# A change to a kernel

A Trainium2 kernel in Tile for eight cores. Each change is traced through the code before it is run; then its result is given, and at the end why.

## The reference

~~~python
import jax, jax.numpy as jnp
from jax import lax
import numpy as np
D_MODEL = 2048
BATCH = 1
SEQ = 256
DEPTH = 1
CHUNK = 64
Q_BLOCK = 128
MIX_WIDTH = D_MODEL
EPS = 1e-6
MLA_HEADS = 8
MLA_Q_LORA = 512
MLA_KV_LORA = 256
MLA_NOPE = 128
MLA_ROPE = 64
MLA_V = 128
ROPE_BASE = 10000.0
SB_HEADS = 8
SB_DIM = 64
FOX_HEADS = 8
FOX_DIM = 64
IN_SIZES = (MLA_Q_LORA, MLA_KV_LORA, MLA_ROPE, 3 * SB_HEADS * SB_DIM, 3 * FOX_HEADS * FOX_DIM, FOX_HEADS)
IN_WIDTH = MLA_Q_LORA + MLA_KV_LORA + MLA_ROPE + 3 * SB_HEADS * SB_DIM + 3 * FOX_HEADS * FOX_DIM + FOX_HEADS
OUT_SIZES = (MLA_HEADS * MLA_V, SB_HEADS * SB_DIM, FOX_HEADS * FOX_DIM)
D_FF = 4 * D_MODEL
kernel_name = 'hybrid_mla_stickbreak_fox_block'
def rms_norm(x, g):
    xf = x.astype(jnp.float32)
    y = xf * lax.rsqrt(jnp.mean(xf * xf, axis=-1, keepdims=True) + EPS)
    return (y * g.astype(jnp.float32)).astype(x.dtype)
def split_sizes(p, sizes):
    idx, acc = [], 0
    for s in sizes[:-1]:
        acc += s
        idx.append(acc)
    return jnp.split(p, idx, axis=-1)
def rope_tables(seq_len, dim):
    pos = jnp.arange(seq_len, dtype=jnp.float32)
    inv = ROPE_BASE ** (-jnp.arange(0, dim, 2, dtype=jnp.float32) / dim)
    ang = pos[:, None] * inv[None, :]
    return jnp.cos(ang), jnp.sin(ang)
def apply_rope(x, cos, sin):
    x1, x2 = jnp.split(x.astype(jnp.float32), 2, axis=-1)
    return jnp.concatenate([x1 * cos - x2 * sin, x2 * cos + x1 * sin], axis=-1).astype(x.dtype)
def head_rms_norm(o, g):
    B, S, H, d = o.shape
    return rms_norm(o, g.reshape(H, d)).reshape(B, S, H * d)
def mla_attention(q_nope, q_rope, k_nope, k_rope, v):
    S = q_nope.shape[1]
    scale = (MLA_NOPE + MLA_ROPE) ** -0.5
    outs = []
    for i in range(S // Q_BLOCK):
        q0, q1 = i * Q_BLOCK, (i + 1) * Q_BLOCK
        s = (jnp.einsum('bqhd,bkhd->bhqk', q_nope[:, q0:q1], k_nope[:, :q1])
             + jnp.einsum('bqhd,bkd->bhqk', q_rope[:, q0:q1], k_rope[:, :q1])).astype(jnp.float32) * scale
        t_pos = jnp.arange(q0, q1)[:, None]
        s_pos = jnp.arange(q1)[None, :]
        allowed = s_pos < (t_pos // CHUNK + 1) * CHUNK
        p = jax.nn.softmax(jnp.where(allowed, s, -jnp.inf), axis=-1)
        outs.append(jnp.einsum('bhqk,bkhd->bqhd', p.astype(v.dtype), v[:, :q1]))
    return jnp.concatenate(outs, axis=1)
def stick_breaking_attention(q, k, v):
    S, d = q.shape[1], q.shape[3]
    scale = d ** -0.5
    outs = []
    for i in range(S // Q_BLOCK):
        q0, q1 = i * Q_BLOCK, (i + 1) * Q_BLOCK
        z = jnp.einsum('bqhd,bkhd->bhqk', q[:, q0:q1], k[:, :q1]).astype(jnp.float32) * scale
        t_pos = jnp.arange(q0, q1)[:, None]
        s_pos = jnp.arange(q1)[None, :]
        strict = s_pos < t_pos
        log_keep = jnp.where(strict, jax.nn.log_sigmoid(-z), 0.0)
        log_stick = lax.cumsum(log_keep, axis=3, reverse=True) - log_keep
        a = jnp.where(strict, jnp.exp(jax.nn.log_sigmoid(z) + log_stick), 0.0)
        outs.append(jnp.einsum('bhqk,bkhd->bqhd', a.astype(v.dtype), v[:, :q1]))
    return jnp.concatenate(outs, axis=1)
def forgetting_attention(q, k, v, log_f):
    S, d = q.shape[1], q.shape[3]
    scale = d ** -0.5
    F = jnp.swapaxes(jnp.cumsum(log_f, axis=1), 1, 2)
    outs = []
    for i in range(S // Q_BLOCK):
        q0, q1 = i * Q_BLOCK, (i + 1) * Q_BLOCK
        s = jnp.einsum('bqhd,bkhd->bhqk', q[:, q0:q1], k[:, :q1]).astype(jnp.float32) * scale
        s = s + F[:, :, q0:q1, None] - F[:, :, None, :q1]
        t_pos = jnp.arange(q0, q1)[:, None]
        s_pos = jnp.arange(q1)[None, :]
        p = jax.nn.softmax(jnp.where(s_pos <= t_pos, s, -jnp.inf), axis=-1)
        outs.append(jnp.einsum('bhqk,bkhd->bqhd', p.astype(v.dtype), v[:, :q1]))
    return jnp.concatenate(outs, axis=1)
def setup_float32(seed: int = 0) -> dict:
    key = jax.random.key(0)
    ks = jax.random.split(key, 20)
    n = jax.random.normal
    f32 = jnp.float32
    L, D = DEPTH, D_MODEL
    return {
        'x': n(ks[0], (BATCH, SEQ, D), f32),
        'c': n(ks[1], (BATCH, D), f32),
        'w_ada': n(ks[2], (L, D, 6 * D), f32) * (0.5 * D ** -0.5),
        'b_ada': n(ks[3], (L, 6 * D), f32) * 0.01,
        'norm_mix': 1.0 + 0.02 * n(ks[4], (L, D), f32),
        'w_in': n(ks[5], (L, D, IN_WIDTH), f32) * D ** -0.5,
        'q_norm': 1.0 + 0.02 * n(ks[6], (L, MLA_Q_LORA), f32),
        'w_uq': n(ks[7], (L, MLA_Q_LORA, MLA_HEADS * (MLA_NOPE + MLA_ROPE)), f32) * MLA_Q_LORA ** -0.5,
        'kv_norm': 1.0 + 0.02 * n(ks[8], (L, MLA_KV_LORA), f32),
        'w_ukv': n(ks[9], (L, MLA_KV_LORA, MLA_HEADS * (MLA_NOPE + MLA_V)), f32) * MLA_KV_LORA ** -0.5,
        'b_forget': 0.1 * n(ks[10], (L, FOX_HEADS), f32),
        'out_norm': 1.0 + 0.02 * n(ks[11], (L, MIX_WIDTH), f32),
        'w_out': n(ks[12], (L, MIX_WIDTH, D), f32) * MIX_WIDTH ** -0.5,
        'norm_ffn': 1.0 + 0.02 * n(ks[13], (L, D), f32),
        'w_ff1': n(ks[14], (L, D, D_FF), f32) * D ** -0.5,
        'w_ff2': n(ks[15], (L, D_FF, D), f32) * D_FF ** -0.5,
        'final_norm': 1.0 + 0.02 * n(ks[16], (D,), f32),
    }
def reference_float32(x, c, w_ada, b_ada, norm_mix, w_in, q_norm, w_uq, kv_norm, w_ukv, b_forget,
              out_norm, w_out, norm_ffn, w_ff1, w_ff2, final_norm):
    B, S, _ = x.shape
    cos, sin = rope_tables(S, MLA_ROPE)
    c_act = jax.nn.silu(c)
    for l in range(DEPTH):
        mod = c_act @ w_ada[l] + b_ada[l]
        sh_a, sc_a, g_a, sh_m, sc_m, g_m = [m[:, None, :] for m in jnp.split(mod, 6, axis=-1)]
        h = rms_norm(x, norm_mix[l]) * (1.0 + sc_a) + sh_a
        p = h @ w_in[l]
        p_cq, p_ckv, p_kr, p_sb, p_fox, p_f = split_sizes(p, IN_SIZES)
        q = (rms_norm(p_cq, q_norm[l]) @ w_uq[l]).reshape(B, S, MLA_HEADS, MLA_NOPE + MLA_ROPE)
        kv = (rms_norm(p_ckv, kv_norm[l]) @ w_ukv[l]).reshape(B, S, MLA_HEADS, MLA_NOPE + MLA_V)
        q_nope = q[..., :MLA_NOPE]
        q_rope = apply_rope(q[..., MLA_NOPE:], cos[None, :, None, :], sin[None, :, None, :])
        k_nope, v_mla = kv[..., :MLA_NOPE], kv[..., MLA_NOPE:]
        k_rope = apply_rope(p_kr, cos[None], sin[None])
        o_mla = mla_attention(q_nope, q_rope, k_nope, k_rope, v_mla)
        q_sb, k_sb, v_sb = [t.reshape(B, S, SB_HEADS, SB_DIM) for t in jnp.split(p_sb, 3, axis=-1)]
        o_sb = stick_breaking_attention(q_sb, k_sb, v_sb)
        q_fx, k_fx, v_fx = [t.reshape(B, S, FOX_HEADS, FOX_DIM) for t in jnp.split(p_fox, 3, axis=-1)]
        log_f = jax.nn.log_sigmoid((p_f + b_forget[l]).astype(jnp.float32))
        o_fx = forgetting_attention(q_fx, k_fx, v_fx, log_f)
        g_mla, g_sb, g_fx = split_sizes(out_norm[l], OUT_SIZES)
        o = jnp.concatenate([head_rms_norm(o_mla, g_mla), head_rms_norm(o_sb, g_sb),
                             head_rms_norm(o_fx, g_fx)], axis=-1)
        x = x + g_a * (o @ w_out[l])
        h = rms_norm(x, norm_ffn[l]) * (1.0 + sc_m) + sh_m
        x = x + g_m * (jnp.square(jax.nn.relu(h @ w_ff1[l])) @ w_ff2[l])
    return rms_norm(x, final_norm)
_drawn_inputs = setup_float32
def setup_float32(seed=0):
    import zlib
    import numpy as np
    out = dict(_drawn_inputs(seed))
    spreads = {}
    factors = {'b_ada': 2.997,
     'norm_mix': 8.0,
     'q_norm': 8.0,
     'kv_norm': 8.0,
     'b_forget': 8.0,
     'out_norm': 21.845,
     'norm_ffn': 16.76,
     'final_norm': 24.563}
    for name, (base, spread) in spreads.items():
        noise = np.random.default_rng([zlib.crc32(name.encode()), seed]).standard_normal(out[name].shape)
        drawn = base * np.exp(spread * noise) if base else spread * noise
        out[name] = __import__('jax').numpy.asarray(drawn.astype(out[name].dtype))
    for name, factor in factors.items():
        out[name] = (out[name] * factor).astype(out[name].dtype)
    return out
def setup_inputs():
    return {k: jnp.asarray(v).astype(jnp.bfloat16) for k, v in setup_float32(0).items()}
def reference(**inputs):
    out = reference_float32(**{k: v.astype(jnp.float32) for k, v in inputs.items()})
    return jax.tree.map(lambda v: v.astype(jnp.bfloat16), out)
~~~

## The kernel

This version passes the check below. Parts that the changes do not touch are left out, as marked.

~~~python
from contextlib import ExitStack
import numpy as np
import concourse.bass as bass
import concourse.tile as tile
from concourse import mybir
CORES = ("core_a", "core_b", "hbm")
BF = mybir.dt.bfloat16
F16 = mybir.dt.float16
F32 = mybir.dt.float32
ACT = mybir.ActivationFunctionType
OP = mybir.AluOpType
AX = mybir.AxisListType
ET = mybir.EngineType
EPS = 1e-6
NEG = -1e30
def input_shard_spec():
    return {
        "w_uq": (None, None, CORES),
        "w_ukv": (None, None, CORES),
        "w_out": (None, None, CORES),
        "norm_mix": (None, CORES),
        "norm_ffn": (None, CORES),
        "w_ff1": (None, None, CORES),
        "w_ff2": (None, CORES, None),
        "final_norm": (CORES,),
        "b_forget": (None, CORES),
    }
def rope_table():
    pos = np.arange(256, dtype=np.float32)
    inv = np.float32(10000.0) ** (-np.arange(0, 64, 2, dtype=np.float32) / np.float32(64))
    ang = pos[:, None] * inv[None, :].astype(np.float32)
    c, s = np.cos(ang).T, np.sin(ang).T
    return np.concatenate([c, c, s, s], axis=0).astype(np.float16)
def gate_rows():
    m = np.zeros((8, 128), np.float16)
    m[np.arange(8), 120 + np.arange(8)] = 1.0
    return m
def kernel(tc: tile.TileContext, ins: dict, outs: list) -> None:
    nc = tc.nc
    out = outs[0]
    V, S, G, T = nc.vector, nc.scalar, nc.gpsimd, nc.tensor
    table = nc.inline_tensor(rope_table())
    gates = nc.inline_tensor(gate_rows())
    def mm(o, lhsT, rhs, start, stop):
        return T.matmul(o, lhsT, rhs, start=start, stop=stop, skip_group_check=True)
    with ExitStack() as late:
# ... lines 47 to 49 left out
        def sb(shape, dt, name):
            return sp.tile(shape, dt, name=name, tag=name)
        early = tc.sbuf_pool(name="early", bufs=1)
        ep = early.__enter__()
        def eb(shape, dt, name, tag=None, bufs=1):
            return ep.tile(shape, dt, name=name, tag=tag or name, bufs=bufs)
        def acc(name, shape=(128, 512), dt=F32):
            return pp.tile(list(shape), dt, name=name, tag="acc")
        def tmp(name, shape=(128, 512), dt=F32):
            return pp.tile(list(shape), dt, name=name, tag="tmp")
        S.preload_act_table_set("natural_log_exp_and_others")
        cb = sb([128, 16], BF, "cb")
        S.dma_start(out=cb[:], in_=ins["c"][0].rearrange("(p k) -> p k", k=16))
        wukv = sb([128, 2, 256], BF, "wukv")
        S.dma_start(out=wukv[:], in_=ins["w_ukv"][0].rearrange("(k p) n -> p k n", p=128))
# ... lines 65 to 69 left out
        def after(d, i):
            tc.add_manual_dep(d.ins, i.ins.name,
                              mybir.DependencyInfo(mybir.DependencyClass.Sync, mybir.DependencyReason.DATA),
                              reason="keeps the DMA queues free for an exchange")
        def ld(o, i, depth=4, hold=None):
            d = nc.sync.dma_start(out=o, in_=i)
            if len(chain) >= depth:
                after(d, chain[-depth])
            if hold is not None:
                after(d, hold)
            chain.append(d)
            return d
# ... lines 82 to 84 left out
        def ada_tile(blk):
            return eb([128, 16, 256], BF, f"wa{blk}", tag="wa", bufs=4)
        def ada_load(blk, k0=0, k1=16, step=4, **kw):
            for k in range(k0, k1, step):
                ld(wa[blk][:, k:min(k + step, k1), :], wada[:, k:min(k + step, k1), bass.ds(pid * 256 + blk * 2048, 256)], **kw)
# ... lines 90 to 94 left out
        S.dma_start(out=vr[0:2, :], in_=ins["norm_mix"][0].rearrange("(k p) -> k p", p=128))
# ... lines 96 to 110 left out
        wo = sb([128, 16, 256], BF, "wo")
        w1 = sb([128, 8, 2, 1024], BF, "w1")
        w1src = ins["w_ff1"][0].rearrange("(r j p) n -> p r j n", p=128, j=2)
        w2a = sb([128, 8, 1024], BF, "w2a")
        w2src = ins["w_ff2"][0].rearrange("(k p) n -> p k n", p=128)
        def w2_load(dst, n):
            for k in (0, 2, 4, 6):
                ld(dst[:, k:k + 2, (n % 2) * 512:(n % 2) * 512 + 512], w2src[:, k:k + 2, n * 512:(n + 1) * 512])
        def w3_load(j, hold):
            for r0 in (0, 4):
                ld(w3[:, j, r0:r0 + 4, :], win[:, j, r0:r0 + 4, bass.ds(pid * 384 + 832, 384)], hold=hold)
                hold = None
        def loads_attention(hold):
            ld(wuq[:, :, 0:192], ins["w_uq"][0].rearrange("(k p) n -> p k n", p=128), hold=hold)
            nc.sync.dma_start(out=cs[:], in_=table[:, :])
            wa[2] = ada_tile(2)
            ada_load(2, 0, 12)
        def wo_load(b, hold=None):
            if b:
                ld(wo[b * 64 - 64:b * 64, 8:16, :],
                   ins["w_out"][0, 512 + b * 512:1024 + b * 512, :].rearrange("(r p) n -> p r n", p=64), hold=hold)
                return
            for r0 in (0, 4):
                ld(wo[:, r0:r0 + 4, :], ins["w_out"][0, r0 * 128:r0 * 128 + 512, :].rearrange("(r p) n -> p r n", p=128))
        def loads_rest(hold):
            ada_load(2, 12, 16, hold=hold)
            wa[4] = ada_tile(4)
            ada_load(4)
            wo_load(0)
            wo_load(1)
            wo_load(2)
            wa[3] = ada_tile(3)
            ada_load(3, 0, 4)
        def w1_load(j, rs, hold=None):
            for r in rs:
                ld(w1[:, r, j, :], w1src[:, r, j, :], hold=hold)
                hold = None
        def loads_ffn(hold):
            w1_load(0, range(2, 8), hold)
            w1_load(1, range(8))
            w2_load(w2a, 0)
            w2_load(w2a, 1)
        def select(t, pat, base, mul, op, f):
            G.affine_select(out=t, in_=t, pattern=pat, compare_op=op, fill=f, base=base, channel_multiplier=mul)
        def const(shape, dt, name, fill, sel=()):
            t = sb(shape, dt, name)
            G.memset(t[:], fill)
            for a in sel:
                select(t[:], *a)
            return t
        a2s = sb([128, 8, 128], F16, "a2s")
        V.memset(a2s[:], 0.0)
        eps = sb([128, 1], F32, "eps")
        V.memset(eps[:], EPS)
        one1 = sb([128, 1], F32, "one1")
        V.memset(one1[:], 1.0)
        ones = sb([128, 128], BF, "ones")
        V.memset(ones[:], 1.0)
        ident = const([128, 128], BF, "ident", 1.0, [([[-1, 128]], 0, 1, OP.is_equal, 0.0)])
        ident16 = sb([128, 128], F16, "ident16")
        V.tensor_copy(ident16[:], ident[:])
        filler = a2s[:].rearrange("p s n -> p (s n)")[:, 0:256]
        ssx_all = sb([128, 8, 2], F32, "ssx_all")
# ... lines 174 to 178 left out
        oa_all = sb([128, 8, 256], BF, "oa_all")
        ss_all = sb([8, 2, 256], BF, "ss_all")
        rs_all = [sb([128, 8, 256], BF, f"rs_all{h}") for h in range(2)]
        ss3_all = [sb([128, 8, 3], F32, f"ss3_all{h}") for h in range(2)]
        yfin = [sb([128, 8, 258], BF, f"yfin{h}") for h in range(2)]
        y_all = [t[:, :, 0:257] for t in yfin]
        fin = [t[:, :, 0:256] for t in yfin]
        shm_all = sb([128, 8, 2], BF, "shm_all")
        shared = [shm_all, ssx_all, *h_all, pg, ssp_all, a2r, ob_all, oa_all, ss_all, *rs_all, *ss3_all, *yfin]
        with tc.collective(replica_groups=[list(range(8))], sems=24, shared_outs=[t[:] for t in shared]) as cc:
            sems = list(cc.sems)
            def send(dst, src, repeat=None, rearrange=None):
                sem = sems.pop(0)
                inc = cc.remote_dma_broadcast_einops(dst, src, remote_sem=sem, repeat=repeat, rearrange=rearrange)
                cc.wait_inc(sem, inc, acquire=[dst])
            GATHER = "R p f -> S p R f"
            SCATTER = "R p S f -> S p R f"
# ... lines 196 to 210 left out
            ce = sb([128, 16], F32, "ce")
            S.activation(ce[:], cb[:], ACT.Exp, scale=-1.0)
            V.tensor_scalar_add(ce[:], ce[:], 1.0)
            V.reciprocal(ce[:], ce[:])
            ca = sb([128, 16], F16, "ca")
            V.tensor_mul(ca[:], ce[:], cb[:])
            mps = acc("mps")
            def mod_steps(k0, k1):
                for k in range(k0, k1):
                    for j in range(4):
                        mm(mps[:, j:j + 1], wa[1 - j // 2][:, k, (j % 2) * 128:(j % 2) * 128 + 128], ca[:, k:k + 1],
                           k == 0 and j == 0, k == 15)
            mod_steps(0, 8)
            rx = sb([128, 2], F32, "rx")
            V.reduce_sum(rx[:], ssx_all[:].rearrange("p r t -> p t r"), axis=AX.X)
            S.activation(rx[:], rx[:], ACT.Ln, scale=1.0 / 2048, bias=eps[:])
            S.activation(rx[:], rx[:], ACT.Exp, scale=-0.5)
            S.dma_start(out=gr[0:4, :], in_=ins["q_norm"][0].rearrange("(k p) -> k p", p=128))
            S.dma_start(out=gr[4:6, :], in_=ins["kv_norm"][0].rearrange("(k p) -> k p", p=128))
# ... lines 230 to 237 left out
            for t in range(2):
                V.tensor_scalar(xs[:, t, :], xo[:, t, :], rx[:, t:t + 1], None, op0=OP.mult)
            xsp = tmp("xsp", (128, 1024), F16)
            for j in range(2):
                for t in range(2):
                    T.transpose(xsp[:, j * 256 + t * 128:j * 256 + (t + 1) * 128], xs[:, t, j * 128:(j + 1) * 128], ident16[:])
            xsT = sb([128, 2, 256], F16, "xsT")
            V.tensor_copy(xsT[:], xsp[:, 0:512].rearrange("p (j n) -> p j n", j=2))
            vtp = tmp("vtp", (128, 1024), BF)
            T.transpose(vtp[:, 0:14], vr[:], ident[0:14, 0:14])
            vc = sb([128, 14], F32, "vc")
            V.tensor_copy(vc[:], vtp[:, 0:14])
            def bcol(b):
                return vc[:, 2 + b:14:6]
# ... lines 252 to 261 left out
            def h_of(j):
                ho = sb([128, 256], F16, f"ho{j}")
                op = V.tensor_scalar(ho[:], xsT[:, j, :], modc[:, j:j + 1], modc[:, 2 + j:3 + j], op0=OP.mult, op1=OP.add)
                send(h_all[j][:], ho[:], repeat=GATHER)
                return op
            w3_load(0, h_of(0))
            w3_load(1, None)
            xop = tmp("xop", (128, 1024), BF)
            for j in range(2):
                for t in range(2):
                    T.transpose(xop[:, j * 256 + t * 128:j * 256 + (t + 1) * 128], xo[:, t, j * 128:(j + 1) * 128], ident[:])
            xoT = sb([128, 2, 256], F32, "xoT")
            V.tensor_copy(xoT[:], xop[:, 0:512].rearrange("p (j n) -> p j n", j=2))
# ... lines 275 to 283 left out
            G.memset(blk[64:128, 64:128], 1.0)
            ones8 = const([8, 128], BF, "ones8", 1.0)
            fones = const([128, 128], BF, "fones", 1.0)
            G.memset(fones[:, 0:64], 0.0)
# ... lines 288 to 294 left out
            vb = const([128, 4, 128], BF, "vb", 0.0)
            warm = tmp("warm")
            for i in range(15):
                mm(warm[:, 0:256], ident16[:], filler, i == 0, i == 14)
            KS = [(j, r) for j in range(2) for r in range(8)]
            pm = acc("pm")
            p3 = [acc(f"p3{i}") for i in range(3)]
            p3.append(tmp("p3b"))
            def pm_step(k):
                j, r = KS[k]
                mm(pm[:, 0:256], wm[:, j, r, :], h_all[j][:, r, :], k == 0, k == 15)
            def p3_step(k, i):
                j, r = KS[k]
                if i < 2:
                    mm(p3[i][:, 0:256], w3[:, j, r, i * 128:(i + 1) * 128], h_all[j][:, r, :], k == 0, k == 15)
                    return
                for t in range(2):
                    mm(p3[2 + t][:, 0:128], w3[:, j, r, 256:384], h_all[j][:, r, t * 128:(t + 1) * 128], k == 0, k == 15)
            for k in range(8):
                pm_step(k)
            vtg = tmp("vtg", (128, 1024), BF)
            T.transpose(vtg[:, 0:8], gr[:], ident[0:8, 0:8])
            gc = sb([128, 8], F32, "gc")
            V.tensor_copy(gc[:], vtg[:, 0:8])
# ... lines 319 to 333 left out
            for k in (4, 5, 6, 7, 8, 9):
                if k == 6:
                    sst = tmp("sst")
                    mm(sst[0:1, 0:256], ones[:, 0:1], sqp[:], True, True)
                    sso = sb([1, 2, 256], BF, "sso")
                    S.copy(sso[:, 0, :], sst[0:1, 0:256])
                    V.tensor_sub(sso[:, 1, :], sst[0:1, 0:256], sso[:, 0, :])
                    send(ssp_all[:], sso[:], repeat="R p a f -> S (R p) a f")
                for i in range(3):
                    p3_step(k, i)
            vtp2 = tmp("vtp2", (128, 1024), BF)
            T.transpose(vtp2[:, 0:4], vr2[:], ident[0:4, 0:4])
            vc2 = sb([128, 4], F32, "vc2")
            V.tensor_copy(vc2[:], vtp2[:, 0:4])
# ... lines 348 to 353 left out
            def put(eng, pid_e, i, half, t):
                src = p3[i][:, t * 128:(t + 1) * 128] if i < 2 else p3[2 + t][:, 0:128]
                rows = slice(64 * t, 64 * t + 64)
                dst = a2s[rows, bass.ds((pid_e * 6 + 2 * i + half) & 7, 1), :]
                op = (V.tensor_copy if eng is V else S.copy)(dst, src[64 * half:64 * half + 64, :].unsqueeze(1))
                for o, e, u in puts:
                    if e is not eng and u == t:
                        tc.declare_no_dep(op.ins, o.ins, reason="different slots")
                puts.append((op, eng, t))
                return op
# ... lines 364 to 373 left out
            TILES = ((0, 128), (128, 256))
            st = tmp("st")
            gt = acc("gt")
            rp = tmp("rp")
            kps = acc("kps")
            qps = acc("qps")
            vps = acc("vps")
            z = tmp("z")
            fs = tmp("fs")
            for t in range(2):
                mm(gt[:, t:t + 1], pg[:, 7, t * 128:(t + 1) * 128], gsel[:], t == 0, True)
# ... lines 385 to 389 left out
            rkb = sb([128, 256], F32, "rkb")
            S.activation(rkb[:], st[:, 256:512], ACT.Ln, scale=4096.0 / 256, bias=eps[:])
            S.activation(rkb[:], rkb[:], ACT.Exp, scale=-0.5)
            rk = sb([128, 256], F16, "rk")
            V.tensor_mul(rk[:], gt[:, 256:512], cs[:])
# ... lines 395 to 404 left out
            S.activation(fa[:], fx[:], ACT.Abs)
            S.activation(fa[:], fa[:], ACT.Exp, scale=-1.0)
            qnT = sb([128, 256], F16, "qnT")
            S.copy(qnT[:], qps[:, 0:256])
            S.activation(fa[:], fa[:], ACT.Ln, bias=one1[:])
            rkk = sb([128, 256], F16, "rkk")
            S.copy(rkk[:], st[:, 0:256])
            for t in range(2):
                for a in range(2):
# ... lines 414 to 416 left out
            rc = sb([128, 4], F32, "rc")
            S.activation(rc[:], gt[:, 8:12], ACT.Ln, scale=4096.0 / 256, bias=eps[:])
            S.activation(rc[:], rc[:], ACT.Exp, scale=-0.5)
            ms_ = tmp("msc")
            for t, (lo, n) in enumerate(TILES):
                mm(ms_[:, lo + n - 128:lo + n], ident[:], mchunk[:], t == 0, False)
            for t in range(2):
                mm(z[:, 256 * t:256 * t + 128], ident[:], mstrict[:], t == 0, False)
            for t, (lo, n) in enumerate(TILES):
                qs = slice(t * 128, (t + 1) * 128)
                mm(ms_[:, lo:lo + n], rq[:, qs], rkk[:, 0:n], False, False)
                mm(ms_[:, lo:lo + n], qnT[:, qs], knT[:, 0:n], False, True)
            def got(t, p, rows=slice(0, 128)):
                e = ((p + 2) >> 3, (p >> 2) + 1, (((p + 6) >> 3) & 1) + 2)[t % 3]
                return a2r[rows, bass.ds(e + 4 * (t // 3), 1), :].squeeze(1)
# ... lines 432 to 434 left out
            def kq(i, eng, p, parts=((0, 0), (0, 1), (1, 0), (1, 1))):
                for a, h in parts:
                    dst, t, c = ((k3, 3 * i + 1, 32.0), (q3, 3 * i, 16.0))[a]
                    eng.tensor_scalar(dst[i][:, h * 128:(h + 1) * 128], got(t, p, slice(64 * h, 64 * h + 64)), c, None,
                                      op0=OP.mult)
            lf = sb([128, 2], F32, "lf")
            V.scalar_tensor_tensor(out=lf[:], in0=fx[:], scalar=0.0, in1=fa[:], op0=OP.max, op1=OP.add)
            kq(0, V, pid_v, ((0, 0), (0, 1)))
            lfh = sb([128, 2, 2], F16, "lfh")
            V.tensor_copy(lfh[:, 0, :], lf[:])
            kq(0, V, pid_v, ((1, 0), (1, 1)))
            V.tensor_sub(lfh[:, 1, :], lf[:], lfh[:, 0, :])
            kq(1, G, pid_g)
            mm(z[:, 0:256], k3[0][0:64, 0:128], q3[0][0:64, :], False, False)
            mm(z[:, 256:384], k3[0][0:64, 128:256], q3[0][0:64, 128:256], False, False)
            for t, (lo, n) in enumerate(TILES):
                mm(fs[:, lo + n - 128:lo + n], ident[:], mcaus[:], t == 0, False)
            for i in range(2):
                f0, f1 = (lfh[:, i, t:t + 1].to_broadcast([128, 128]) for t in range(2))
                mm(fs[:, 0:128], f0, ptri[:, 0:128], False, False)
                mm(fs[:, 128:384], f0, ptri[:], False, False)
                mm(fs[:, 256:384], f1, ptri[:, 0:128], False, False)
            for t in range(2):
                for k in range(2):
                    mm(vps[:, t * 128:(t + 1) * 128], pg[:, 4 + k, t * 128:(t + 1) * 128], wukv[:, k, 128:256], k == 0 and t == 0, k == 1)
            qsc = sb([128, 2], F32, "qsc")
            V.tensor_scalar(qsc[:], rc[:, 0:4:2], float(4096 * 192.0 ** -0.5), None, op0=OP.mult)
            for i in range(2):
                G.tensor_copy(v3[i][:], got(3 * i + 2, pid_g))
            def sm_max(sc, scale, name):
                mx = sb([128, 2], F32, name + "mx")
                for t, (lo, n) in enumerate(TILES):
                    V.reduce_max(mx[:, t:t + 1], sc[:, lo:lo + n], axis=AX.X)
                if scale is None:
                    V.tensor_scalar(mx[:], mx[:], -1.0, None, op0=OP.mult)
                else:
                    V.scalar_tensor_tensor(out=mx[:], in0=mx[:], scalar=-1.0, in1=scale[:], op0=OP.mult, op1=OP.mult)
                return mx
            def sm_exp(sc, mx, scale, name):
                pb = sb([128, 384], BF, name + "pb")
                for t, (lo, n) in enumerate(TILES):
                    S.activation(pb[:, lo:lo + n], sc[:, lo:lo + n], ACT.Exp, bias=mx[:, t:t + 1],
                                 scale=1.0 if scale is None else scale[:, t:t + 1])
                return pb
            pts = tmp("pts", (128, 1024), BF)
            def sm_t(pb, lo, name):
                for i in range(3):
                    T.transpose(pts[:, lo + i * 128:lo + (i + 1) * 128], pb[:, i * 128:(i + 1) * 128], ident[:])
                pT = sb([128, 384], BF, name + "pT")
                V.tensor_copy(pT[:], pts[:, lo:lo + 384])
                return pT
            last_op = [None]
            def weigh(o, v, w, first, final):
                mm(o[:, 0:256], v(0), w[:, 0:256], first, False)
                mm(o[:, 128:256], v(1), w[:, 256:384], False, final)
            def head_sq(o, l, name):
                so = sb([128, 256], BF, name + "so")
                l2 = sb([128, 256], BF, name + "l2")
                if name == "m":
                    S.square(so[:], o[:, 0:256])
                S.activation(l2[:], l[:, 0:256], ACT.Square, scale=EPS ** 0.5)
                if name == "b":
                    S.square(so[:], o[:, 0:256])
                return so, l2
            def head_stat(o, so, l2, onesm):
                mm(o[:, 256:512], onesm[:], l2[:], False, False)
                mm(o[:, 256:512], onesm[:], so[:], False, True)
            def head_rsqrt(o, n, name, **kw):
                rn = sb([128, 256], F32, name + "rn")
                S.activation(rn[:], o[:, 256:512], ACT.Ln, scale=1.0 / n, **kw)
                return rn
            def head_norm(o, rn, gcol, name):
                S.activation(rn[:], rn[:], ACT.Exp, scale=-0.5)
                oT = sb([128, 256], BF, name + "oT")
                last_op[0] = V.scalar_tensor_tensor(out=oT[:], in0=o[:, 0:256], scalar=gcol, in1=rn[:], op0=OP.mult, op1=OP.mult)
                return oT
            mmx = sm_max(ms_, qsc, "m")
            vsc = sb([128, 4], F32, "vsc")
            V.tensor_scalar(vsc[:], rc[:], 64.0, None, op0=OP.mult)
            ze = sb([128, 384], F32, "ze")
            S.activation(ze[:], z[:, 0:384], ACT.Abs)
            mpb = sm_exp(ms_, mmx, qsc, "m")
            S.activation(ze[:], ze[:], ACT.Exp, scale=-1.0)
            S.activation(ze[:], ze[:], ACT.Ln, bias=one1[:])
            for t, (lo, n) in enumerate(TILES):
                mm(fs[:, lo:lo + n], q3[1][:, t * 128:(t + 1) * 128], k3[1][:, 0:n], False, True)
            vtok = acc("vtok", (128, 8, 64))
            for i in range(2):
                mm(vtok[:, 2 * i:2 * i + 2, :].rearrange("p t f -> p (t f)"), v3[i][:], ident16[:], i == 0, True)
            vm = sb([128, 2, 128], BF, "vm")
            for t in range(2):
                V.tensor_scalar(vm[:, t, :], vps[:, t * 128:(t + 1) * 128], vsc[:, 2 * t + 1:2 * t + 2], None, op0=OP.mult)
            fpb = sb([128, 384], BF, "fpb")
            def fpb_put(t):
                lo, n = TILES[t]
                S.activation(fpb[:, lo:lo + n], fs[:, lo:lo + n], ACT.Exp, bias=fmx[:, t:t + 1])
            mp2 = acc("mp2")
            def mod_cols(lo, w, mp2=mp2, k0=0, k1=16):
                for i in range(2):
                    for k in range(k0, k1):
                        mm(mp2[:, lo + i:lo + i + 1], w[:, k, i * 128:i * 128 + 128], ca[:, k:k + 1], False, k == 15)
            def busy(n, mp2=mp2, start=False):
                for i in range(n):
                    mm(mp2[:, 256:512], ident16[:], filler, start and i == 0, True)
            busy(1, start=True)
            mpT = sm_t(mpb, 0, "m")
            fmx = sm_max(fs, None, "f")
            def vb_put(i):
                V.tensor_scalar(vb[:, 2 * i:2 * i + 2, i * 64:i * 64 + 64], vtok[:, 2 * i:2 * i + 2, :], 64.0, None, op0=OP.mult)
            vb_put(0)
            spb = sb([128, 384], BF, "spb")
            V.scalar_tensor_tensor(out=spb[:], in0=z[:, 0:384], scalar=0.0, in1=ze[:], op0=OP.max, op1=OP.add)
            vb_put(1)
            busy(2)
            oa = acc("oa")
            ob = acc("ob")
            fsums = acc("fsums")
            busy(2)
            weigh(oa, lambda t: vm[:, t, :], mpT, True, True)
            weigh(ms_, lambda t: ones[:], mpT, True, True)
            sq_a = head_sq(oa, ms_, "m")
            fpb_put(0)
            fpb_put(1)
            mod_cols(2, wa[4], k1=8)
            head_stat(oa, *sq_a, ones)
            mm(z[:, 0:384], nrev[:], spb[:], False, False)
            mm(z[:, 128:256], nones[:], spb[:, 256:384], False, True)
            fpT = sm_t(fpb, 384, "f")
            rn_m = head_rsqrt(oa, 128, "m")
            ab = sb([128, 384], BF, "ab")
            S.activation(ab[:], z[:, 0:384], ACT.Exp)
            oaT = head_norm(oa, rn_m, vc2[:, 0:1], "m")
            send(oa_all[:], oaT[:], repeat=GATHER)
            ada_load(3, 4, 9, 5, hold=last_op[0])
            mod_cols(0, wa[2])
            weigh(fsums, lambda t: fones[:], fpT, True, True)
            weigh(ob, lambda t: vb[:, 2 + t, :], fpT, True, False)
            weigh(ob, lambda t: vb[:, t, :], ab, False, True)
            sq_b = head_sq(ob, fsums, "b")
            mod_cols(2, wa[4], k0=8)
            head_stat(ob, *sq_b, blk)
            ga = sb([128, 2], F32, "ga")
            V.tensor_add(ga[:], mp2[:, 0:2], bcol(2))
            am = sb([128, 2], F32, "am")
            V.scalar_tensor_tensor(out=am[:], in0=mp2[:, 2:4], scalar=1.0, in1=bcol(4), op0=OP.add, op1=OP.add)
            V.tensor_mul(am[:], am[:], vc2[:, 2:4])
            gaa = sb([128, 2], F32, "gaa")
            V.tensor_mul(gaa[:], ga[:], am[:])
            xoa = sb([128, 2, 256], F32, "xoa")
            for j in range(2):
                V.tensor_scalar(xoa[:, j, :], xoT[:, j, :], am[:, j:j + 1], None, op0=OP.mult)
            obT = head_norm(ob, head_rsqrt(ob, 64, "b", bias=epsb[:]), vc2[:, 1:2], "b")
            send(ob_all[:], obT[:], repeat=GATHER)
            ada_load(3, 9, 16, 4, hold=last_op[0])
            w1_load(0, range(1))
            for n in (0, 512):
                ld(w1[:, 1, 0, n:n + 512], w1src[:, 1, 0, n:n + 512])
            mp4 = tmp("mp4")
            busy(8, mp4, True)
            yj = [sb([128, 256], BF, f"yj{j}") for j in range(2)]
            shm = sb([128, 2], BF, "shm")
            xp = [acc(f"xp{j}") for j in range(2)]
            for j in range(2):
                for r in range(8):
                    mm(xp[j][:, 0:256], wo[:, r, j * 128:(j + 1) * 128], oa_all[:, r, :], r == 0, False)
            x2T = sb([128, 2, 256], F32, "x2T")
            sq2 = sb([128, 2, 256], BF, "sq2")
            x2h = sb([128, 2, 2, 256], BF, "x2h")
            x2 = sb([128, 2, 256], F32, "x2")
            def xp_b(j, rs):
                for r in rs:
                    mm(xp[j][:, 0:256], wo[:, 8 + r, j * 128:(j + 1) * 128], ob_all[:, r, :], False, r == 7)
            def y_of(j, lo=0, hi=256):
                V.scalar_tensor_tensor(out=yj[j][:, lo:hi], in0=xp[j][:, lo:hi], scalar=gaa[:, j:j + 1],
                                       in1=xoa[:, j, lo:hi], op0=OP.mult, op1=OP.add)
                send(y_all[j][:, :, lo:hi], yj[j][:, lo:hi], repeat=GATHER)
            def x2_of(j):
                V.scalar_tensor_tensor(out=x2T[:, j, :], in0=xp[j][:, 0:256], scalar=ga[:, j:j + 1], in1=xoT[:, j, :],
                                       op0=OP.mult, op1=OP.add)
                S.copy(x2h[:, 0, j, :], x2T[:, j, :])
                S.square(sq2[:, j, :], x2T[:, j, :])
            def x2_low(j):
                V.tensor_sub(x2h[:, 1, j, :], x2T[:, j, :], x2h[:, 0, j, :])
            xp_b(0, range(8))
            y_of(0, 0, 128)
            x2_of(0)
            y_of(0, 128, 256)
            mod_cols(0, wa[3], mp4, 0, 12)
            xp_b(1, range(3))
            mod_cols(0, wa[3], mp4, 12, 16)
            loads_ffn(V.tensor_add(shm[:], mp4[:, 0:2], bcol(3)))
            x2_low(0)
            send(shm_all[:], shm[:], repeat=GATHER)
            for i in range(2):
                G.tensor_copy(y_all[i][:, :, 256:257], shm_all[:, :, i:i + 1])
            xp_b(1, range(3, 8))
            y_of(1)
            x2p = acc("x2p")
            for t in range(2):
                for a in range(2):
                    mm(x2p[:, t * 128:(t + 1) * 128], x2h[:, a, 0, t * 128:(t + 1) * 128], ident[:], t + a == 0, a == 1)
            S.copy(x2[:, :, 0:128], x2p[:, 0:256].rearrange("p (t n) -> p t n", t=2))
            busy(3, mp4)
            x2_of(1)
            x2_low(1)
            early.__exit__(None, None, None)
            lp = late.enter_context(tc.sbuf_pool(name="late", bufs=1, reuse_waits="tile"))
            cur = [16448 + 8192]
            def lb(shape, dt, name, off=None):
                if off is None:
                    off = cur[0]
                    cur[0] += (int(np.prod(shape[1:])) * (4 if dt == F32 else 2) + 63) // 64 * 64
                return lp.tile(shape, dt, name=name, tag=name, offset=off)
            w2b = lb([128, 8, 1024], BF, "w2b", 0)
            wa[5] = lb([128, 16, 256], BF, "wa5", 16448)
            w2_load(w2b, 2)
            w2_load(w2b, 3)
            fnb = lb([128, 256], BF, "fnb")
            ld(fnb[:], ins["final_norm"][:].unsqueeze(0).to_broadcast([128, 256]))
            ada_load(5, 0, 8)
            ada_load(5, 8, 16)
            x3 = [lb([128, 256], F32, f"x3{h}") for h in range(2)]
            yf = [lb([128, 256], BF, f"yf{h}") for h in range(2)]
            j3 = [lb([128, 256], BF, f"j3{h}") for h in range(2)]
            uT = lb([128, 8, 256], BF, "uT")
            part = [lb([128, 8, 256], BF, f"part{h}") for h in range(2)]
            up = [(acc if f < 4 else tmp)(f"up{f}") for f in range(8)]
            def ff1(j, rs, fs_):
                for r in rs:
                    for f in fs_:
                        mm(up[f][:, 0:257], w1[:, r, j, f * 128:(f + 1) * 128], y_all[j][:, r, :], j + r == 0, (j, r) == (1, 7))
            F = range(8)
            for lo, hi in ((0, 128), (128, 257)):
                for r in range(2):
                    for f in F:
                        mm(up[f][:, lo:hi], w1[:, r, 0, f * 128:(f + 1) * 128], y_all[0][:, r, lo:hi], r + lo == 0, False)
            ssr = sb([1, 2, 256], BF, "ssr")
            for t in range(2):
                cols = slice(t * 128, (t + 1) * 128)
                for j in range(2):
                    mm(up[6 + t][0:1, 257:385], ones[:, 0:1], sq2[:, j, cols], False, j == 1)
                V.tensor_copy(ssr[:, 0, cols], up[6 + t][0:1, 257:385])
                V.tensor_sub(ssr[:, 1, cols], up[6 + t][0:1, 257:385], ssr[:, 0, cols])
            send(ss_all[:], ssr[:], repeat="R p a f -> S (R p) a f")
            for t in range(2):
                u = up[4 + t][:, 257:385]
                for a in range(2):
                    mm(u, x2h[:, a, 1, t * 128:(t + 1) * 128], ident[:], False, a == 1)
                S.copy(x2[:, t, 128:256], u)
            ff1(0, range(2, 8), F)
            rfb = sb([128, 2, 128], F32, "rfb")
            for i in range(2):
                for a in range(2):
                    mm(up[4 + i][:, 257:385], ones8[:], ss_all[:, a, i * 128:(i + 1) * 128], False, a == 1)
            for i in range(2):
                S.activation(rfb[:, i, :], up[4 + i][:, 257:385], ACT.Ln, scale=1.0 / 2048, bias=eps[:])
            S.activation(rfb[:], rfb[:], ACT.Exp, scale=-0.5)
            rfb = rfb[:].rearrange("p i n -> p (i n)")
            ff1(1, range(4), F)
            bf = sb([128, 8], F32, "bf")
            uts = {}
            uts_ = [lb([128, 256], F32, f"ut{i}") for i in range(8)]
            def square(f):
                u = uts[f][:]
                if f in (0, 2, 4):
                    G.tensor_mul(uT[:, f, :], u, u)
                elif f in (3, 6):
                    S.square(uT[:, f, :], u)
                else:
                    V.tensor_mul(uT[:, f, :], u, u)
            for f in range(8):
                ff1(1, range(4, 8), [f])
                ut = uts_[f % 4]
                V.tensor_mul(ut[:], up[f][:, 0:256], rfb)
                V.tensor_copy(bf[:, f:f + 1], up[f][:, 256:257])
                uts[f] = uts_[4 + f % 4]
                S.activation(uts[f][:], ut[:], ACT.Relu, bias=bf[:, f:f + 1])
                if f > 1:
                    square(f - 2)
            square(6)
            square(7)
            gmb = uts_[0]
            def ff2_rows(n):
                w, c = (w2a, w2b)[n // 2], (n % 2) * 512
                fp = acc(f"fp0{n}")
                for k in range(8):
                    mm(fp[:], uT[:, k, 0:128], w[:, k, c:c + 512], k == 0, k == 7)
                src = fp[:].rearrange("p (s n) -> p s n", s=2)
                V.tensor_copy(part[0][:, 2 * n:2 * n + 1, :], src[:, 0:1, :])
                S.copy(part[0][:, 2 * n + 1:2 * n + 2, :], src[:, 1:2, :])
            PIECES = (slice(0, 64), slice(64, 128), slice(128, 208), slice(208, 256))
            def ff2_cols(q, halves=(0, 1)):
                cols = PIECES[q]
                for half in halves:
                    fp = (acc, tmp)[half](f"fp1{q}{half}", (128, 4, 128))
                    fp = fp[:, 0:4, 0:cols.stop - cols.start]
                    for k in range(8):
                        mm(fp, uT[:, k, 128:256], (w2a, w2b)[half][:, k, :].rearrange("p (d n) -> p d n", d=4)[:, :, cols],
                           k == 0, k == 7)
                    (S.copy if half else V.tensor_copy)(part[1][:, 4 * half:4 * half + 4, cols], fp)
            ss3 = [sb([128, 3], F32, f"ss3{h}") for h in range(2)]
            def finish_x(h, rd, cols, i):
                V.tensor_mul(x3[h][:, cols], rd, gmb[:, cols])
                V.tensor_add(x3[h][:, cols], x3[h][:, cols], x2[:, h, cols])
                if i == 2:
                    V.scalar_tensor_tensor(out=j3[h][:, cols], in0=x3[h][:, cols], scalar=1.0, in1=x3[h][:, cols], op0=OP.mult,
                                           op1=OP.mult, accum_out=ss3[h][:, i:i + 1])
                else:
                    S.activation(j3[h][:, cols], x3[h][:, cols], ACT.Square, accum_out=ss3[h][:, i:i + 1])
                V.tensor_mul(yf[h][:, cols], x3[h][:, cols], fnb[:, cols])
            def s3_of(h):
                s3 = sb([128, 1], F32, f"s3{h}")
                V.reduce_sum(s3[:], ss3_all[h][:], axis=AX.XY)
                S.activation(s3[:], s3[:], ACT.Ln, scale=1.0 / 2048, bias=eps[:])
                S.activation(s3[:], s3[:], ACT.Exp, scale=-0.5)
                return s3
            def scale_out(h, r0, r1, s3, q, eng=V):
                if eng is S:
                    S.mul(part[h][:, r0:r1, :], fin[h][:, r0:r1, :], s3[:])
                else:
                    V.tensor_scalar(part[h][:, r0:r1, :], fin[h][:, r0:r1, :], s3[:], None, op0=OP.mult)
                q.dma_start(out=out[0, h * 128:(h + 1) * 128, r0 * 256:r1 * 256],
                            in_=part[h][:, r0:r1, :].rearrange("p r n -> p (r n)"))
            for n in range(4):
                ff2_rows(n)
            send(rs_all[0][:], part[0][:], rearrange=SCATTER)
            ff2_cols(0)
            ff2_cols(1)
            send(rs_all[1][:, :, 0:128], part[1][:, :, 0:128], rearrange=SCATTER)
            rd0 = uts_[5]
            V.reduce_sum(rd0[:], rs_all[0][:].rearrange("p r f -> p f r"), axis=AX.X)
            gmp = acc("gmp")
            for i in range(2):
                for k in range(16):
                    mm(gmp[:, i:i + 1], wa[5][:, k, i * 128:i * 128 + 128], ca[:, k:k + 1], i + k == 0, k == 15)
            gmc = sb([128, 2], F16, "gmc")
            for i in range(2):
                S.activation(gmc[:, i:i + 1], gmp[:, i:i + 1], ACT.Identity, bias=vc[:, 7 + 6 * i:8 + 6 * i])
            rd1 = uts_[6]
            V.reduce_sum(rd1[:, 0:128], rs_all[1][:, :, 0:128].rearrange("p r f -> p f r"), axis=AX.X)
            ff2_cols(2, (0,))
            for i in range(2):
                mm(gmp[:, 256 + i * 128:384 + i * 128], gmc[:, i:i + 1].to_broadcast([128, 128]), ident16[:], False, True)
            S.copy(gmb[:], gmp[:, 256:512])
            ff2_cols(2, (1,))
            send(rs_all[1][:, :, 128:208], part[1][:, :, 128:208], rearrange=SCATTER)
            V.memset(ss3[0][:, 1:3], 0.0)
            finish_x(0, rd0[:], slice(0, 256), 0)
            send(ss3_all[0][:], ss3[0][:], repeat=GATHER)
            send(fin[0][:, :, 0:128], yf[0][:, 0:128], repeat=GATHER)
            ff2_cols(3)
            send(rs_all[1][:, :, 208:256], part[1][:, :, 208:256], rearrange=SCATTER)
            send(fin[0][:, :, 128:256], yf[0][:, 128:256], repeat=GATHER)
            finish_x(1, rd1[:, 0:128], slice(0, 128), 0)
            send(fin[1][:, :, 0:128], yf[1][:, 0:128], repeat=GATHER)
            def finish_last(i, cols):
                rd = (acc, tmp, acc)[i](f"rd1{i}")
                for r in range(8):
                    mm(rd[:, cols], ident[:], rs_all[1][:, r, cols], r == 0, r == 7)
                finish_x(1, rd[:, cols], cols, i)
            s30 = s3_of(0)
            finish_last(1, slice(128, 208))
            send(fin[1][:, :, 128:208], yf[1][:, 128:208], repeat=GATHER)
            finish_last(2, slice(208, 256))
            send(ss3_all[1][:], ss3[1][:], repeat=GATHER)
            send(fin[1][:, :, 208:256], yf[1][:, 208:256], repeat=GATHER)
            for r0, r1, eng in ((0, 1, S), (1, 3, V), (3, 5, S), (5, 8, V)):
                scale_out(0, r0, r1, s30, nc.sync, eng)
            s31 = s3_of(1)
            for i, (r0, r1) in enumerate(((0, 1), (1, 3), (3, 5), (5, 7), (7, 8))):
                scale_out(1, r0, r1, s31, nc.sync if i % 2 else S)
~~~

## The check

Each version is built for the chip and then run in the instruction-level simulator with its race detector on. The run must end, and the outputs must be finite and agree with the reference within bounds. A version can fail by a data race, a semaphore race, a deadlock, NaN or inf, wrong values, a read of memory that it has not written, or a refusal by the build. The simulator fills memory that was never written with NaN and refuses most reads of bytes that still belong to an earlier tile. Tile gives a tile its slot at its first write; tiles of one tag take their slots in the order in which the code first writes them, while other ready work may be reordered; a deadlock over slots is found when the kernel is built.

## Change 1, to the kernel above

~~~diff
--- before.py
+++ after.py
@@ -629,12 +629,14 @@
                 G.tensor_copy(y_all[i][:, :, 256:257], shm_all[:, :, i:i + 1])
             xp_b(1, range(3, 8))
             y_of(1)
-            x2p = acc("x2p")
-            for t in range(2):
-                for a in range(2):
-                    mm(x2p[:, t * 128:(t + 1) * 128], x2h[:, a, 0, t * 128:(t + 1) * 128], ident[:], t + a == 0, a == 1)
-            S.copy(x2[:, :, 0:128], x2p[:, 0:256].rearrange("p (t n) -> p t n", t=2))
-            busy(3, mp4)
+            up = [(acc if f < 4 else tmp)(f"up{f}") for f in range(8)]
+            def x2_back(j):
+                for t in range(2):
+                    u = up[4 - 2 * j + t][:, 257:385]
+                    for a in range(2):
+                        mm(u, x2h[:, a, j, t * 128:(t + 1) * 128], ident[:], j + a == 0, a == 1)
+                    S.copy(x2[:, t, j * 128:(j + 1) * 128], u)
+            x2_back(0)
             x2_of(1)
             x2_low(1)
             early.__exit__(None, None, None)
@@ -658,36 +660,33 @@
             j3 = [lb([128, 256], BF, f"j3{h}") for h in range(2)]
             uT = lb([128, 8, 256], BF, "uT")
             part = [lb([128, 8, 256], BF, f"part{h}") for h in range(2)]
-            up = [(acc if f < 4 else tmp)(f"up{f}") for f in range(8)]
             def ff1(j, rs, fs_):
                 for r in rs:
                     for f in fs_:
                         mm(up[f][:, 0:257], w1[:, r, j, f * 128:(f + 1) * 128], y_all[j][:, r, :], j + r == 0, (j, r) == (1, 7))
             F = range(8)
             for lo, hi in ((0, 128), (128, 257)):
-                for r in range(2):
-                    for f in F:
-                        mm(up[f][:, lo:hi], w1[:, r, 0, f * 128:(f + 1) * 128], y_all[0][:, r, lo:hi], r + lo == 0, False)
+                for fs_ in ((0, 1, 2, 4, 5, 6, 7), (3,)):
+                    for r in range(2):
+                        for f in fs_:
+                            mm(up[f][:, lo:hi], w1[:, r, 0, f * 128:(f + 1) * 128], y_all[0][:, r, lo:hi],
+                               r + lo == 0 and f not in (4, 5), False)
             ssr = sb([1, 2, 256], BF, "ssr")
             for t in range(2):
                 cols = slice(t * 128, (t + 1) * 128)
                 for j in range(2):
-                    mm(up[6 + t][0:1, 257:385], ones[:, 0:1], sq2[:, j, cols], False, j == 1)
-                V.tensor_copy(ssr[:, 0, cols], up[6 + t][0:1, 257:385])
-                V.tensor_sub(ssr[:, 1, cols], up[6 + t][0:1, 257:385], ssr[:, 0, cols])
+                    mm(up[t][0:1, 257:385], ones[:, 0:1], sq2[:, j, cols], False, j == 1)
+                V.tensor_copy(ssr[:, 0, cols], up[t][0:1, 257:385])
+                V.tensor_sub(ssr[:, 1, cols], up[t][0:1, 257:385], ssr[:, 0, cols])
             send(ss_all[:], ssr[:], repeat="R p a f -> S (R p) a f")
-            for t in range(2):
-                u = up[4 + t][:, 257:385]
-                for a in range(2):
-                    mm(u, x2h[:, a, 1, t * 128:(t + 1) * 128], ident[:], False, a == 1)
-                S.copy(x2[:, t, 128:256], u)
+            x2_back(1)
             ff1(0, range(2, 8), F)
             rfb = sb([128, 2, 128], F32, "rfb")
             for i in range(2):
                 for a in range(2):
-                    mm(up[4 + i][:, 257:385], ones8[:], ss_all[:, a, i * 128:(i + 1) * 128], False, a == 1)
+                    mm(up[6 + i][:, 257:385], ones8[:], ss_all[:, a, i * 128:(i + 1) * 128], False, a == 1)
             for i in range(2):
-                S.activation(rfb[:, i, :], up[4 + i][:, 257:385], ACT.Ln, scale=1.0 / 2048, bias=eps[:])
+                S.activation(rfb[:, i, :], up[6 + i][:, 257:385], ACT.Ln, scale=1.0 / 2048, bias=eps[:])
             S.activation(rfb[:], rfb[:], ACT.Exp, scale=-0.5)
             rfb = rfb[:].rearrange("p i n -> p (i n)")
             ff1(1, range(4), F)
~~~

### Trace

1. The diff, in order.
 - Hunk 1a: tile `x2p` (tag acc) and its merged copy go, and so does `busy(3, mp4)`.
 - Hunk 1b: the `up` list is created earlier (up0-3 on tag acc, up4-7 on tag tmp).
 - Hunk 1c: `x2_back(j)` is new. It transposes x2h of half j into columns 257:385 of `up[4 - 2 * j + t]`, and S copies to `x2[:, t, j*128:...]`. `x2_back(0)` is called before `x2_of(1)`.
 - Hunk 2a: the old creation of `up` goes.
 - Hunk 2b: the first ff1 loops run f = 0,1,2,4,5,6,7 and then f = 3; start is off for f = 4, 5.
 - Hunk 2c: the sums of squares move from up6/7 to up0/1.
 - Hunk 2d: the second half of x2 moves from up4/5 to up2/3 through `x2_back(1)`.
 - Hunk 2e: the rfb broadcast moves from up4/5 to up6/7.

2. Removal of `x2p` and of `busy(3, mp4)`. `x2p` has no other reader in the printed lines. `busy` writes mp4 columns 256:512, while the only read of mp4 is `V.tensor_add(shm[:], mp4[:, 0:2], bcol(3))`. The removed matmuls carried no data, so mp4 simply frees after shm. That closes it.

3. Does `x2_back(0)` fill x2 as before? j = 0: t = 0 uses up[4], t = 1 uses up[5]. The matmul takes `x2h[:, a, 0, t*128:...]` as lhsT and ident as rhs, so the product is the transpose in fp32. Start is `j + a == 0`, so a = 0 clears the bank and writes, and a = 1 adds the low part. The copy goes to `x2[:, t, 0:128]`, a [128,128] destination for a [128,128] source on S, which may read PSUM. x2h[:, 0, 0] comes from `x2_of(0)` and x2h[:, 1, 0] from `x2_low(0)`, both earlier in the code. The bytes have writers before the read.

4. Are the accumulation bits of up4/up5 right without start in ff1? The start matmul in columns 257:385 clears has_written for the whole 2 KiB bank over all four quadrants (output is 128 partitions); the Trainium skill on PSUM states this bank × quadrant clearing. Bits then stand at 257:385 only. First trip lo = 0, r = 0, f = 4: start is False, bits of 0:128 are clear, so it overwrites. r = 1: adds. lo = 128, r = 0: columns 128:257 clear, overwrite; r = 1 adds. Later `ff1(0, range(2, 8), F)` has j + r >= 2, so no start clears again, and `ff1(1, ...)` has j + r >= 1. Column 257 is not touched by 0:257. The accumulation is sound if the start comes first in the queue.

5. Could the start matmul of `x2_back(0)` be placed after an ff1 matmul on up4, clearing its partial sums? Both access one bank of one tile, and Tile's dependency tracking is by bank, with queue order for two TensorE instructions in code order. The same dependence carries the start at columns 0:128 ahead of the 128:257 matmuls in every up tile. Moreover the tile's first write in the code is the start matmul. It closes on bank-level tracking.

6. up0-3 and up6-7: start is `r + lo == 0 and f not in (4, 5)`, so at lo = 0, r = 0 each gets exactly one start. For f = 3 this runs in the second `fs_` pass, still r = 0 then r = 1 within lo = 0, before lo = 128. Each f sees r = 0,1 once per lo; none is missed or doubled (7 + 1 = 8).

7. Sums of squares in up0/up1. t = 0: `up[0][0:1, 257:385]`, start False, bits there clear from step 6, so j = 0 overwrites and j = 1 adds. V reads row 0, columns 257:385; no other write reaches those columns in up0/up1. sq2[:, 1] is written by `x2_of(1)` before. This closes.

8. `x2_back(1)`: index 4 - 2 + t gives up[2], up[3]. j + a is 1 then 2, so no start; bits of 257:385 are clear after the ff1 start; a = 0 overwrites, a = 1 adds. Were start set here it would ruin ff1 sums; it is not. x2h[:, 0, 1] and x2h[:, 1, 1] come from `x2_of(1)` and `x2_low(1)`. Destination `x2[:, t, 128:256]`, as in the removed block.

9. rfb in up6/up7, columns 257:385: are there leftovers to accumulate on? The squares moved to up0/1 and x2 to up2-5, so these columns have clear bits; a = 0 overwrites, a = 1 adds the residual row. In the earlier code they went on top of x2 in up4/5, a small offset against a sum over 2048 squares. The new values are the cleaner ones. The reads by S name the same `up[6 + i]`.

10. Slots. The bufs of the PSUM pool are in left-out lines, but eight up tiles live at once and eight banks imply four per tag. acc first writes: xp0, xp1, up0, up1, up2, up3, in code order. up0 and up1 can take banks of ob and fsums or the earlier tiles; up2 can need xp0, whose last reader is `x2_of(0)`; up3 can need xp1, whose readers are `y_of(1)` and `x2_of(1)`. Does `x2_of(1)` wait on up3? It needs xp1, ga, xoT on V, and on S its copy follows the copies of `x2_back(0)`, which need only up4/up5. No cycle, and f = 3 is written last for this reason.

11. tmp order: up4, up5, up6, up7. The earlier tmp tiles z, fs, msc, pts all have their last reads in the attention part, and mp4 in the shm add, all ahead in the code and independent of up. The matmuls wait for them without being waited on. No cycle here either.

12. Engine conflicts: S reads up4/5 while ff1 writes other columns of the same bank, V reads up0/1, S reads up2/3. Each is a pair of two engines on one tile, which Tile serializes by bank.

13. Weighing: no fault found. The riskiest new access is the unstarted ff1 write into up4/5, closed by `j + a == 0` in `x2_back(0)` clearing the bank beforehand. The forecast is that the version passes, with residual risk in the unseen pool lines.

Verdict before the run: it passes the check (chance of passing: 90 in 100).

### Result

The version passed the check.

## Why change 1 passed

A near version gave wrong values:

~~~text
AssertionError: relative error 4.226722e-02 > 2e-2
assert 0.042267222454436995 < 0.02
~~~

From that version to this one:

~~~diff
--- before.py
+++ after.py
@@ -633,5 +633,5 @@
             def x2_back(j):
                 for t in range(2):
-                    u = up[4 + t][:, 257:385]
+                    u = up[4 - 2 * j + t][:, 257:385]
                     for a in range(2):
                         mm(u, x2h[:, a, j, t * 128:(t + 1) * 128], ident[:], j + a == 0, a == 1)
@@ -676,7 +676,7 @@
                 cols = slice(t * 128, (t + 1) * 128)
                 for j in range(2):
-                    mm(up[6 + t][0:1, 257:385], ones[:, 0:1], sq2[:, j, cols], False, j == 1)
-                V.tensor_copy(ssr[:, 0, cols], up[6 + t][0:1, 257:385])
-                V.tensor_sub(ssr[:, 1, cols], up[6 + t][0:1, 257:385], ssr[:, 0, cols])
+                    mm(up[t][0:1, 257:385], ones[:, 0:1], sq2[:, j, cols], False, j == 1)
+                V.tensor_copy(ssr[:, 0, cols], up[t][0:1, 257:385])
+                V.tensor_sub(ssr[:, 1, cols], up[t][0:1, 257:385], ssr[:, 0, cols])
             send(ss_all[:], ssr[:], repeat="R p a f -> S (R p) a f")
             x2_back(1)
@@ -685,7 +685,7 @@
             for i in range(2):
                 for a in range(2):
-                    mm(up[4 + i][:, 257:385], ones8[:], ss_all[:, a, i * 128:(i + 1) * 128], False, a == 1)
+                    mm(up[6 + i][:, 257:385], ones8[:], ss_all[:, a, i * 128:(i + 1) * 128], False, a == 1)
             for i in range(2):
-                S.activation(rfb[:, i, :], up[4 + i][:, 257:385], ACT.Ln, scale=1.0 / 2048, bias=eps[:])
+                S.activation(rfb[:, i, :], up[6 + i][:, 257:385], ACT.Ln, scale=1.0 / 2048, bias=eps[:])
             S.activation(rfb[:], rfb[:], ACT.Exp, scale=-0.5)
             rfb = rfb[:].rearrange("p i n -> p (i n)")
~~~

The version holds because the second half of x2 lands where no has_written bit stands. In `x2_back(0)` the flag `j + a == 0` clears the banks of `up[4]` and `up[5]` and sets bits in columns 257:385. The ff1 matmuls for f = 4 and 5 carry no start, so those bits stay set. `x2_back(1)` also has no start, since j + a is 1, then 2. With `up[4 - 2 * j + t]` it goes to `up[2]` and `up[3]`, whose only start was ff1's at columns 0:128. Columns 257:385 are clear there, so a = 0 overwrites and a = 1 adds the low part.

The near version had `up[4 + t]` for both halves. Its second pass met set bits and added the second half to the first, and `S.copy` wrote that sum to `x2[:, t, 128:256]`. The values stay finite, which fits the message: relative error 4.226722e-02 against 2e-2. The near version also kept the rfb broadcast in `up[4 + i]`, where its unstarted matmuls added to that same sum; the kernel before the change did so on top of the second half alone and passed. How the error divides between the two is not run.

The deciding rule is on the Trainium skill's PSUM page: a matmul without the start flag adds where the bit is set and overwrites where it is clear. In the kernel before the change, the first half had its own tile `x2p`, so `up[4 + t]` was clear there for the second half.

On a chip. No chip run of this version is shown, and a pass in the simulator leaves that open.

The trace in hindsight. Step 8 decided it, with step 4 on the bits: "bits of 257:385 are clear after the ff1 start; a = 0 overwrites, a = 1 adds". The near version breaks that, and with it step 9, since its rfb broadcast meets set bits in `up[4]` and `up[5]`.

Step 10 is false at "xp0, whose last reader is `x2_of(0)`": `y_of(0, 128, 256)` stands after `x2_of(0)` and reads xp[0] too. The finding of no cycle survives, since that read does not depend on the up tiles.

Step 10 also guesses four slots per tag from left-out lines, and step 11 leans on the same unseen pool; the pass settles that the build found no deadlock over slots. Step 5 closes "on bank-level tracking", but between two TensorE matmuls Tile gives queue order only; that order is what keeps the start first, and the correct values bear it out. Step 5 is also too wide at "in every up tile": `up[4]` and `up[5]` have no start at columns 0:128, and their only start is the one at columns 257:385.

To carry over. When a change reuses columns of a PSUM bank for a second matmul group without a start flag, check whether an earlier group already set the has_written bits of those columns since the last start in that bank; if so, the new group adds to the old values.
